# A change to a kernel

A Trainium2 kernel in Tile. Each change is traced through the code before it is run; then its result is given, and at the end why.

## The inputs

From the reference program:

~~~python
D_MODEL = 2048
BATCH = 1
SEQ = 256
DEPTH = 2
CHUNK = 64
Q_BLOCK = 128
N_MIXERS = 2
N_A = (DEPTH + 1) // 2
N_B = DEPTH // 2
SB_HEADS = 16
SB_HEAD_DIM = D_MODEL // SB_HEADS
SB_IN = 3 * SB_HEADS * SB_HEAD_DIM
DSA_HEADS = 16
DSA_KV_HEADS = 4
DSA_GROUP = DSA_HEADS // DSA_KV_HEADS
DSA_HEAD_DIM = D_MODEL // DSA_HEADS
IDX_HEADS = 16
IDX_HEAD_DIM = 64
IDX_TOPK_MAX = 256
DSA_SIZES = (DSA_HEADS * DSA_HEAD_DIM,
             DSA_KV_HEADS * DSA_HEAD_DIM,
             DSA_KV_HEADS * DSA_HEAD_DIM,
             IDX_HEADS * IDX_HEAD_DIM,
             IDX_HEAD_DIM,
             IDX_HEADS)
DSA_IN = sum(DSA_SIZES)
REL_BUCKETS = 32
REL_MAX_DIST = 128
D_FF = 4 * D_MODEL
RMS_EPS = 1e-6
kernel_name = "hybrid_stickbreak_dsa_streaming_trunk"
_drawn_inputs = setup_inputs
def setup_inputs(seed: int = 0) -> dict:
    key = jax.random.key(seed)
    ks = jax.random.split(key, 13)
    f32 = jnp.float32
    d_in = D_MODEL ** -0.5
    return {
        "x": jax.random.normal(ks[0], (BATCH, SEQ, D_MODEL), f32),
        "norm_mix": 1.0 + 0.02 * jax.random.normal(ks[1], (DEPTH, D_MODEL), f32),
        "w_in_a": jax.random.normal(ks[2], (N_A, D_MODEL, SB_IN), f32) * d_in,
        "w_out_a": jax.random.normal(ks[3], (N_A, SB_HEADS * SB_HEAD_DIM, D_MODEL), f32) * (SB_HEADS * SB_HEAD_DIM) ** -0.5,
        "w_in_b": jax.random.normal(ks[4], (N_B, D_MODEL, DSA_IN), f32) * d_in,
        "w_out_b": jax.random.normal(ks[5], (N_B, DSA_HEADS * DSA_HEAD_DIM, D_MODEL), f32) * (DSA_HEADS * DSA_HEAD_DIM) ** -0.5,
        "q_norm_b": 1.0 + 0.02 * jax.random.normal(ks[6], (N_B, DSA_HEAD_DIM), f32),
        "k_norm_b": 1.0 + 0.02 * jax.random.normal(ks[7], (N_B, DSA_HEAD_DIM), f32),
        "rel_bias": 0.5 * jax.random.normal(ks[8], (DSA_HEADS, REL_BUCKETS), f32),
        "norm_mlp": 1.0 + 0.02 * jax.random.normal(ks[9], (DEPTH, D_MODEL), f32),
        "w_up": jax.random.normal(ks[10], (DEPTH, D_MODEL, D_FF), f32) * d_in,
        "w_down": jax.random.normal(ks[11], (DEPTH, D_FF, D_MODEL), f32) * D_FF ** -0.5,
    }
def setup_inputs(seed=0):
    import zlib
    import numpy as np
    out = dict(_drawn_inputs(seed))
    spreads = {}
    factors = {'q_norm_b': 8.0, 'k_norm_b': 8.0}
    for name, (base, spread) in spreads.items():
        noise = np.random.default_rng([zlib.crc32(name.encode()), seed]).standard_normal(out[name].shape)
        drawn = base * np.exp(spread * noise) if base else spread * noise
        out[name] = __import__('jax').numpy.asarray(drawn.astype(out[name].dtype))
    for name, factor in factors.items():
        out[name] = (out[name] * factor).astype(out[name].dtype)
    return out
~~~

## The kernel

This version passes the check below. Parts that the changes do not touch are left out, as marked.

~~~python
import collections
from contextlib import ExitStack
import concourse.bass as bass
import concourse.tile as tile
from concourse import mybir
from concourse.masks import make_identity
from concourse._compat import with_exitstack
F32 = mybir.dt.float32
F32R = mybir.dt.float32r
BF16 = mybir.dt.bfloat16
AF = mybir.ActivationFunctionType
OP = mybir.AluOpType
AX = mybir.AxisListType
PSUM = bass.MemoryType.PSUM
P = 128
D = 2048
S = 256
KT = D // P
HEADS = 16
KV = 4
GRP = HEADS // KV
IDX_D = 64
FF = 4 * D
CHUNK = 64
TOPK = 64
EPS = 1e-6
SCALE = P ** -0.5
NEG = -1e38
TAKEN = -3e38
OFF = -1e30
BUCKET_FROM = list(range(8)) + [8, 12, 16, 23, 32, 46, 64, 91]
REL = 383
WT = 1024
KB = WT // 512
QB = KT // KB
RAW = 6
NEAR = 5
ORDER = "s1a . s1b s5a . s5b s6a s6b . s7a s7b s3a s3b . s2a s4a s2b s4b G0 G1 G2 G3"
DEEP = 3
ADD = lambda p, s: True
LEAD = 2
FRONT = 3
PINNED = 24
WARM = 8
SEVEN = {"a": (0, 2), "b": (1, 3)}
INNER = {"a": (0, 1), "b": (2, 3)}
STEPS = ((37, 42, 42, 44, 45, 48, 50, 59, 59),
         (45, 46, 50, 52, 52, 57, 57, 68, 68),
         (59, 61, 61, 65, 66, 79, 85, 97, 105),
         (67, 73, 75, 79, 86, 89, 90, 107, 113),
         (87, 88, 88, 90, 91, 104, 105, 117, 117),
         (92, 95, 97, 103, 106, 109, 110, 121, 121),
         (107, 112, 114, 115, 116, 118, 118, 124, 124),
# ... lines 54 to 59 stand in the diff
    "mixer": ("G0 H0 s1 G1 s3 H1 G2 s6 H2 s5 G3 s7 H3 s2 G4 H4 s4 G5 H5", dict(
        T1a=1, T2a=3, T3a=5, T4a=11, P1=5, P6=7, P5=10, P7=11)),
    "mixer2": ("G0 H0 s1a s1b s3a s5a G1 H1 s6a s3b s5b G2 s6b s2b s2a H2 s4a s4b s7a s7b G3 H3", dict(
        T1a=1, T2a=4, T3a=5, T4a=13, T1b=3, T2b=8, T3b=11, T4b=13, P1=3, P6=12, P5=17, P7=19)),
}
class Item:
    def __init__(self, src, a, b, mm):
        self.src, self.a, self.b, self.mm, self.post = src, a, b, mm, []
        self.form, self.early, self.alone, self.raw = None, [], False, None
        self.name, self.mms = "", 6 * KB
class Step:
    def __init__(self, eng, cost, f, after, before, takes, uses):
        self.eng, self.cost, self.f, self.after = eng, cost, f, list(after)
        self.before, self.takes, self.uses = list(before), takes, list(uses)
        self.next, self.end, self.slot, self.soon = [], None, None, False
        for kind, other in self.after:
            if kind == "step":
                other.next.append(self)
class Room:
    def __init__(self, ring):
        self.ring, self.users = ring, []
class Plan:
    A, V, MM = 0.965, 1.135, 0.2267
    LAT = {"A": 1.5, "V": 2.0, "S": 2.0, "P": 3.0, "PE": 0.5}
    SURE = 3.0
    CALM = 3.0
    ISSUE = {"S": 0.33, "P": 1.2}
    AHEAD = {"A": 1.2, "V": 2.0}
    def __init__(self, items, lead, bufs, raw):
        self.items, self.lead, self.bufs, self.raw = items, lead, bufs, raw
        self.steps, self.hold, self.busy = [], [], collections.defaultdict(list)
        self.start = self.deep = 0
    def step(self, eng, cost, f, after=(), before=(), takes=None, uses=()):
        s = Step(eng, cost, f, after, before, takes, uses)
        for room in s.uses:
            room.users.append(s)
        if takes is not None:
            takes.users.append(s)
        self.steps.append(s)
        return s
    def run(self, start, rings, extra=16):
        items, lead = self.items, self.lead
        n = len(items)
        at = {id(it): i for i, it in enumerate(items)}
        cost = [it.mms * self.MM + sum(c for e, c in self.busy[i] if e == "PE")
                for i, it in enumerate(items)] + [12 * self.MM] * extra
        ideal = [0.0]
        for c in cost:
            ideal.append(ideal[-1] + c)
# ... lines 109 to 128 left out
        free = {"A": ideal[start], "V": ideal[start], "S": ideal[start], "P": ideal[start], "D": ideal[start]}
        slots = {ring: [(-1.0, None)] * k for ring, k in rings.items()}
# ... lines 131 to 136 left out
        self.held = {index(a): index(b) for a, b in self.hold}
# ... lines 138 to 156 left out
        def room_free(room):
            k = min(range(len(slots[room.ring])), key=lambda k: slot_time(room.ring, k))
            t = slot_time(room.ring, k)
            return k, t
        def slot_time(ring, k):
            t, room = slots[ring][k]
            if room is None:
                return t
            if any(u.end is None for u in room.users):
                return 1e9
            return max(u.end for u in room.users)
# ... lines 168 to 195 left out
        def place(s, i, t):
# ... lines 197 to 207 left out
            out[i].append(s)
            todo.remove(s)
        for i in range(start, n + extra):
            target = min(n, i + lead + 1)
            while split_to < target:
# ... lines 213 to 230 left out
                free["A"] = hi[j] = max(free["A"], r, f) + self.A
                free["V"] = lo[j] = max(free["V"], hi[j]) + self.V
                split_to += 1
            if i + 2 >= n:
                free["A"] = max(free["A"], pe) + self.A
                free["V"] = max(free["V"], free["A"]) + self.V
# ... lines 237 to 266 left out
            for eng, c in self.busy[i]:
                if eng != "PE":
                    free[eng] = max(free[eng], pe) + c
            more = True
            while more:
                more = False
                for s in todo[:60]:
# ... lines 274 to 279 left out
                    else:
                        b = max(free[s.eng], t)
                        nxt = pe + sum(cost[i + 1:i + 1 + lead])
                        room = nxt - (self.V + (self.A if s.eng == "A" else 0)) - b - s.cost
                        soon = [c for k in range(i + 1, i + lead + 1) for e, c in self.busy[k]
                                if e == s.eng]
                        room -= sum(soon) + (self.CALM if soon else 0.0)
# ... lines 287 to 290 left out
                        if not must and (room < self.AHEAD[s.eng] or idle > 0.4
                                         and b > pe or b < landed_at + self.SURE):
                            continue
                        if must and room < -6.0:
# ... lines 295 to 310 left out
def trunk(ctx, tc, x, x_t, gains_t, w_in_a, w_out_a, w_in_b, w_in_b_end, w_out_b, rel_bias, w_up, w_down, out):
# ... lines 312 to 314 left out
    wpool = ctx.enter_context(tc.tile_pool(name="wpool", bufs=3))
    tmp = ctx.enter_context(tc.tile_pool(name="tmp", bufs=2))
# ... lines 317 to 325 left out
    def copy(o, i, scale=1.0):
        pin(act.activation(o, i, AF.Copy, scale=scale))
# ... lines 328 to 336 left out
    def load_xT(n, js=(0, 1)):
        if n % 2 == 0 and 0 in js:
            staged[n // 2] = tmp.tile([P, 4, S], F32, name="jx", bufs=3)
# ... lines 340 to 345 left out
    room = tmp.tile([P, 2 * P], F32, name="junk", bufs=1)
    onesf, trif = room[:, :P], room[:, P:]
# ... lines 348 to 361 left out
    def prep_first(n, after=None):
        r = staged[n // 2][:, 2 * (n % 2):2 * (n % 2) + 2]
        for j in range(2):
            kt = 2 * n + j
            g = gains[:, kt:kt + 1]
            copy(xT[:, kt, 0, :], r[:, j, :], scale=g)
# ... lines 368 to 374 left out
    def later(n, f, *a):
        due[clock[0] + n].append(lambda: f(*a))
    def turned(parts, whole=False):
        n = sum(part.shape[1] // P for part in parts)
        y = tmp.tile([P, 8, P], F32, name="jx", bufs=3)[:, :n, :]
        m = 0
        for part in parts:
# ... lines 382 to 395 left out
    def to_features(parts, place, then, wait=0):
        y = turned(parts)
# ... lines 398 to 405 left out
    def any_tile():
        return tmp.tile([P, 8, P], F32, name="jx", bufs=3)
# ... lines 408 to 422 left out
    def block_room(z):
        return z.rearrange("p (j h) e -> p j (h e)", j=KB)
# ... lines 425 to 442 left out
    def turn(c, col, wait, squares=0):
        parts, high, low = turn_steps(c, col)
        y = y_view(any_tile())
        for t in range(2):
            turn_in(y, 4 * t, parts[t], lambda ins: None)
# ... lines 448 to 479 left out
    def row_scale():
        m = tmp.tile([P, 2], F32, name="rs_m", bufs=1)
        dve.tensor_reduce(m, ss, axis=AX.X, op=OP.add)
# ... lines 483 to 492 left out
    def high_first(wh, wl, tokens=2):
        for parts in (((0, wh), (1, wh)), ((0, wl),)):
            for t in range(tokens):
                for j in range(KB):
                    for part, wx in parts:
                        yield (t, j, part, wx, wx is wh and (j, part) == (0, 0),
                               wx is wl and j == KB - 1)
    def tokens_out(items, key, w, r0, c0, lhs, q, done, alone=False):
        def first(wh, wl):
            acc = accp.tile([P, 2, 512], F32, name="acc")
            accs[key] = [acc[:, t, :] for t in range(2)]
            L = lhs()
# ... lines 505 to 521 left out
        if q == QB - 1 and done is not None:
            it.post.append(lambda: done(accs.pop(key)))
        items.append(it)
# ... lines 525 to 534 left out
    def side_by_side(n, parts, m=2, late=0, turns=False):
        rest = [(g, q) for g in range(m) for q in range(parts - late, parts)]
        return ([(g, q) for q in range(parts - late) for g in range(m)]
                + (sorted(rest, key=lambda gq: gq[::-1]) if turns else rest)
                + [(g, q) for g in range(m, n) for q in range(parts)])
    def out_proj(items, w, L, next_col, m, alone=False):
        for g, q in side_by_side(4, QB, m, 2, alone):
            tokens_out(items, ("wo", g), w, 0, 512 * g, L, q,
                       lambda acc, g=g: add_residual(g, next_col, acc, wait=2 * g if g < m else 0),
                       alone=alone)
    def places():
        hooks = collections.defaultdict(list)
        def at(i, f, *a):
            hooks[i].append(lambda: f(*a))
        return hooks, at
    def sums(at, where, src, s, a, b, n=0):
        st = {}
# ... lines 552 to 570 left out
        for i, step in zip(where, (whole, four, high, low)):
            at(i, step)
    def seven_products(items, at, sec, w, r0, cols, left, role, S, last=False):
# ... lines 574 to 641 left out
        def one_set(n):
            qa, qb = SEVEN[n]
            room = sec[n]
# ... lines 645 to 648 left out
            def load_y():
                keep(nc.sync.dma_start(room["Y"], block(1, qa)))
            def t1():
                room["X"] = room["new X"]()
                keep(dve.tensor_sub(room["X"], room["Y"], raw("s1")))
            def t2():
                keep(dve.tensor_sub(room["Z"], raw("s3"), room["X"]))
            def t3():
                keep(dve.tensor_sub(room["Y"], raw("s3"), room["Y"]))
            def t4():
                keep(dve.tensor_sub(room["Z"], raw("s2"), room["Z"]))
            for name, lhs, src, *to in (
                    ("s1", own(qa, 0), block(0, qa)), ("s2", own(qb, 0), block(0, qb), (0, 0)),
                    ("s3", summed(3), block(1, qb), (1, 0)), ("s4", own(qb, 1), "Z", (0, 1)),
                    ("s5", summed(0), "X"), ("s6", summed(1), "Z"), ("s7", summed(2), "Y")):
                seven[name + n] = seventh(name + n, lhs, src, *to)
            items[max(base - 8, room.get("read", 0) + 1)].early.append(load_y)
            room["read"] = base + order.index("s7" + n) - LEAD
# ... lines 667 to 670 left out
        for name in order:
            it = seven[name] if name in seven else plain("GH".index(name[0]), int(name[1]))
            it.alone = True
            items.append(it)
# ... lines 675 to 678 left out
    class Weave:
        def __init__(self, items, deep=DEEP):
            self.items = items
            self.plan = Plan(items, deep, DEEP + 1, RAW)
            self.room = {n: {} for n in "ab"}
            self.make = {n: {} for n in "ab"}
# ... lines 685 to 688 left out
        def new(self, s, name):
            if name in self.make[s]:
                self.room[s][name] = self.make[s][name]()
            return self.room[s][name]
        def order(self, pairs, tail, names=ORDER):
            for p in pairs:
                for name in names.split():
                    if name != ".":
                        self.add(p, name)
                    elif tail:
                        self.items.append(tail.pop(0))
                tail += [p.by[f"H{i}"] for i in range(4)]
            self.items.extend(tail)
        def spread(self, steps):
            for i, more in steps.items():
                self.fixed[i] += [s.f for s in more]
            for i in sorted(self.fixed):
                past = i - len(self.items) + 1
                if past <= 0:
                    self.items[i].post += self.fixed[i]
                    continue
                for f in self.fixed[i]:
                    self.items[-1].post.append(lambda past=past, f=f: later(past, f))
        def go_around(self, part, cost, last, read_after, before_next, ring="y"):
            y, z = Room(ring), Room("jx")
# ... lines 714 to 722 left out
            a = self.plan.step("V", cost, turn, last, before_next, takes=y)
# ... lines 724 to 726 left out
        def border(self, c, next_col, a, by=99):
            n = len(self.items)
            parts, high, low = turn_steps(c, next_col)
            def squares():
                for t in range(2):
                    junk = tmp.tile([P, 512], BF16, name="junk", bufs=1)
                    keep(act.activation(junk, parts[t], AF.Square, accum_out=ss[:, t, c:c + 1]))
            b, z_in, z = self.go_around(lambda: [(4 * t, parts[t]) for t in range(2)], 1.2,
                                        after(a), [], [], "jx")
            self.plan.step("A", 1.5, squares, after(a), [("mm", n + 5)])
            h = self.plan.step("A", 1.6, lambda: high(by_token(z.tile)), after(z_in), uses=[z])
            self.plan.step("V", 2.0, lambda: low(by_token(z.tile)), after(h), [("mm", n + min(4 * c, by))],
                           uses=[z])
        def out_columns(self, w, left, S, src, ready, free, rooms, order, next_col):
            items, plan = self.items, self.plan
            plan.start, plan.deep = len(items) - 1, len(items) + 9
            for g, q in side_by_side(2, QB, 2, 2):
                tokens_out(items, ("wo", g), w, 0, 512 * g, left, q, None, alone=True)
            rest = items[-4:]
            del items[-4:]
            p = Pair(self, w, 0, [1024, 1536], left, S)
            self.order([p], rest[:], order)
            def since(i):
                return [("done", items[i])] if i is not None and i > plan.start else []
            names = {"s5": "X", "s7": "Y", "s4": "Z"}
            p.rooms_free = lambda s, name: since(rooms.get(s + names[name]))
            def into(c, acc):
                for t in range(2):
                    xc = xs[:, t, c * 512:(c + 1) * 512]
                    keep(dve.tensor_add(xc, acc[t], xc))
            def of_pair(c):
                o = getattr(p, "GH"[c])
                into(2 + c, [o[:, t, :] for t in range(2)])
            outs = [plan.step("V", 1.4, lambda g=g: into(g, accs.pop(("wo", g))),
                              [("done", rest[2 * g + 1])]) for g in range(2)]
            for g in range(2):
                self.border(g, next_col, outs[g], 1)
            p.bank_free = lambda: after(outs[0])
            for i, s in enumerate("ab"):
                self.sums_from(lambda i=i: src(i), since(ready[s]), since(free.get(s)),
                               [("mm", p.by["s5" + s])], lambda part, s=s: S(s, part))
            self.sets_of(p, None)
            self.seeds(p, None)
            self.border(2, next_col, plan.step("V", 1.4, lambda: of_pair(0), ends(p, "G")), 3)
            def last():
                of_pair(1)
                turn(3, next_col, 0, 4)
            self.fixed[len(items) - 1].append(last)
        def sets_of(self, p, prior):
            plan = self.plan
            for s in p.sets:
                R, (qa, qb) = self.room[s], INNER[s]
                by_dma = self.by_dma(p, s)
                by = {k[:2]: v for k, v in p.by.items() if k[0] == "s" and k[2] == s}
                def load_y(s=s, qa=qa):
                    keep(nc.sync.dma_start(self.new(s, "Y"), p.block(1, qa)))
                def t1(s=s, R=R, by=by):
                    keep(dve.tensor_add(self.new(s, "X"), R["Y"], raws_at[id(by["s1"])]))
                def t2(s=s, R=R, by=by):
                    keep(dve.tensor_add(self.new(s, "Z"), R["X"], raws_at[id(by["s3"])]))
                def t3(R=R, qb=qb, by=by, by_dma=by_dma):
                    if by_dma:
                        keep(pool.dma_start(R["Y"], p.block(1, qb), accum_op=OP.add))
                    else:
                        keep(dve.tensor_add(R["Y"], R["Y"], raws_at[id(by["s3"])]))
                def t4(R=R, by=by):
                    keep(dve.tensor_add(R["Z"], R["Z"], raws_at[id(by["s2"])]))
# ... lines 794 to 798 left out
                one = plan.step("V", Plan.V, t1, after(y) + [("raw", by["s1"])] + free("s5"),
                                [("split", by["s5"])])
                two = plan.step("V", Plan.V, t2, after(one) + [("raw", by["s3"])] + free("s4"),
# ... lines 802 to 804 left out
                else:
                    plan.step("V", Plan.V, t3, after(one) + [("raw", by["s3"])],
                              [("split", by["s7"])])
                plan.step("V", Plan.V, t4, after(two) + [("split", by["s6"]), ("raw", by["s2"])],
                          [("split", by["s4"])])
        def seeds(self, p, prior):
# ... lines 811 to 813 left out
            def second():
                p.two = self.copy()
                keep(act.activation(p.two, p.G[:, 1, :], AF.Copy))
            def third():
                p.three = self.copy()
# ... lines 819 to 827 left out
            plan.step("A", 0.5, first, done(p, "s1" + last), needs("s6a", "s2a"))
            a = plan.step("A", 0.5, second, done(p, "s6" + last) + before, needs("s7a"))
            b = plan.step("A", 0.5, third, done(p, "s7" + last) + before, needs("s2a"))
            a = plan.step("V", 0.6, fourth, done(p, "s5" + last) + after(a) + p.bank_free(),
                          needs("s3a"))
            b = plan.step("V", 0.6, fifth, after(a, b) + done(p, "s3" + last), needs("H0"))
            p.seed = [a, b]
        def sums_of(self, a, last, first, z, place):
# ... lines 836 to 842 left out
            def parts():
                return a(), *(place(part).rearrange("p (t k) (a i) -> p t k a i", t=2, a=4)
                              for part in range(2))
            def high():
                r, h, l = parts()
                keep(act.activation(h, r, AF.Copy))
            def low():
                r, h, l = parts()
                keep(dve.tensor_sub(l, r, h.bitcast(F32)))
            b = plan.step("V", 1.36, four, last, uses=[z])
            b = plan.step("A", 0.96, high, after(b), uses=[z])
            plan.step("V", Plan.V, low, after(b), first, uses=[z])
        def sums_from(self, src, ready, free, first, place):
            t, plan = {}, self.plan
            z = Room("jx")
# ... lines 858 to 863 left out
            b = plan.step("V", Plan.V, whole, ready, takes=z)
# ... lines 865 to 876 left out
    class Pair:
        def __init__(self, weave, w, r0, cols, left, S, sets="ab", last=False):
            self.weave, self.w, self.r0, self.cols, self.left = weave, w, r0, cols, left
# ... lines 880 to 884 left out
            for s in sets:
                for name, lhs, src, to in (
                        ("s1", self.own(INNER[s][0], 0), self.block(0, INNER[s][0]), ("G", 1)),
                        ("s5", self.sum(s, 3), "X", None), ("s6", self.sum(s, 0), "Z", ("G", 1)),
                        ("s3", self.sum(s, 1), self.block(1, INNER[s][1]), ("H", 0)),
                        ("s7", self.sum(s, 2), "Y", ("G", 1)),
                        ("s2", self.own(INNER[s][1], 0), self.block(0, INNER[s][1]), ("G", 0)),
                        ("s4", self.own(INNER[s][1], 1), "Z", ("G", 1))):
# ... lines 893 to 902 left out
        def product(self, name, s, lhs, src, to):
# ... lines 904 to 915 left out
            if isinstance(src, str):
                it.form = lambda: self.weave.room[s][src]
# ... lines 918 to 943 left out
    def mlp(l, next_col):
        items = []
        weave = Weave(items)
        plan, room, fixed = weave.plan, weave.room, weave.fixed
        weave.by_dma = ADD
        weave.copy = lambda: sec["pool"].tile([P, 512], F32, name="U", bufs=2)
        weave.y_tile = lambda: sec["pool"].tile([P, 8, P], F32, name="y", bufs=1)
        sec = {}
        def begin(pl):
            sec["pool"] = pl
            sec["Sx"] = pl.tile([P, 2, 2, 4 * KB, P], F32R, name="half", bufs=3)
            for n in "ab":
                sec["Sh", n] = pl.tile([P, 2, 4 * KB, P], F32R, name="S" + n, bufs=1)
                for name in "XYZ":
                    room[n][name] = pl.tile([P, KB, 512], F32, name=name + n, bufs=1)
# ... lines 959 to 964 left out
        def pair(up, f, n, last=False):
            first = 2048 * f if up else 0
            p = Pair(weave, w_up[l] if up else w_down[l], 0 if up else 2048 * f,
# ... lines 968 to 976 left out
        for f in range(3):
            pairs.append(pair(True, f + 1, 0))
# ... lines 979 to 984 left out
        for i in range(5):
            weave.add(up0, f"G{i}", f"H{i}")
        weave.add(up0, "G5", "G6", "G7")
        weave.order(pairs, [up0.by[f"H{i}"] for i in range(5, QB)])
        def must_free(p, c):
            k = pairs.index(p) if p in pairs else -1
            if c == "G":
                return [("mm", pairs[k + 1].by["s3a"])] if k + 1 < len(pairs) else []
            return [("mm", pairs[k + 2].by["s1a"])] if k + 2 < len(pairs) else []
        def up_out(p):
            f, n = p.f, p.n
            for c in range(2):
# ... lines 997 to 999 left out
                if n == 0:
                    s = "ab"[c]
                    hold = (done(ups[3, 1], "G3") if f == 3 else done(prior, "s4a")) if prior else []
                    first = [("mm", below.by["s1" + s])]
                else:
                    hold = (done(pairs[pairs.index(prior) + 1], "s5a") if f < 3 else
                            done(prior, "s4a")) if prior else []
                    first = [("mm", below.by["G0" if c == 0 else "G2"])]
                def part(p=p, col=col):
                    return [(0, getattr(p, col).rearrange("p t e -> p (t e)"))]
                a, z_in, z = weave.go_around(part, 1.16, ends(p, col), hold, must_free(p, col))
# ... lines 1011 to 1015 left out
                def parts(z=z, k=k, f=f):
                    half = sec["half", f, k // 2]
                    hT = half[:, 4 * (k % 2):4 * (k % 2) + 4].rearrange(
                        "p k i (t q) -> p i t k q", t=2)
                    return (by_token(z.tile), *(hT[:, i].rearrange("p t k (a i) -> p t k a i", a=4)
                                                for i in range(2)))
                def high(parts=parts, f=f, k=k):
# ... lines 1023 to 1025 left out
                    r, h, l = parts()
                    keep(act.activation(h, r, AF.Copy))
                def low(parts=parts):
                    r, h, l = parts()
                    keep(dve.tensor_sub(l, r, h.bitcast(F32)))
                r = plan.step("A", 0.96, relu, after(z_in), uses=[z])
                r = plan.step("A", 0.96, square, after(r), uses=[z])
                free = []
                if prior is not None:
                    free = (done(prior, "s2b", "s4b") if n == 0 or f == 3 else
                            done(prior, "H3"))
                    if f == 3 and n == 0:
                        free = done(ups[3, 1], "H3", "s7b")
                h = plan.step("A", 0.96, high, after(r) + free, uses=[z])
                r = plan.step("V", Plan.V, low, after(h), first, uses=[z])
                if n == 0:
                    s_free = done(prior, "s3" + s, "s7" + s) if prior else []
                    weave.sums_of(lambda z=z: by_token(z.tile), after(r) + s_free,
                            [("mm", below.by["s5" + s])], z, lambda part, s=s: sec["Sh", s][:, part])
        def last_column():
            z = Room("jx")
# ... lines 1047 to 1050 left out
            b = plan.step("A", 1.6, lambda: handed["high"](by_token(z.tile)), after(b), uses=[z])
            plan.step("V", 2.1, lambda: handed["low"](by_token(z.tile)), after(b),
                      [("mm", up0.by["G6"])], uses=[z])
        def down_out(p):
            for c in range(2):
# ... lines 1056 to 1063 left out
                def finish(p=p, col=col, g=g):
                    acc = getattr(p, col)
                    parts = [acc[:, 0, :256], acc[:, 0, 256:], acc[:, 1, :256], acc[:, 1, 256:]]
                    if p.last and col == "H":
                        parts[2:] = [p.late[:, i, :256] for i in range(2)]
                    for n, part in enumerate(parts):
# ... lines 1070 to 1072 left out
                if p.last and c == 1:
                    fixed[len(items) - 2].append(lambda p=p: [
                        add_out(1, 3, i, p.H[:, 1, 256 * i:256 * i + 256]) for i in range(2)])
                    fixed[len(items) - 1].append(finish)
                    continue
                a = plan.step("V", 2.0 if final else 1.32, finish if final else into, ends(p, col),
# ... lines 1079 to 1082 left out
                weave.border(g, next_col, a)
# ... lines 1084 to 1094 left out
        for i, s in enumerate("ab"):
            weave.sums_from(lambda i=i: xT[:, 4 * i:4 * i + 4], done(up0, f"G{2 * i}"), [], [("mm", pairs[0].by["s5" + s])],
                            lambda part, i=i: sec["Sx"][:, i, part])
        up_out(up0)
        for prior, p in zip([up0] + pairs, pairs):
# ... lines 1100 to 1102 left out
            weave.sets_of(p, prior if prior.sets else None)
            weave.seeds(p, prior)
            (up_out if p.up else down_out)(p)
        fixed[10].append(stats)
        if next_col is not None:
            fixed[BIAS].append(
                lambda: bias_rows(sec["pool"].tile([P, 512 + REL], F32, name="rows", bufs=1)))
            for n in range(HEADS):
                fixed[BIAS + 14 + 2 * n].append(lambda n=n: bias_spread(n))
        weave.spread(plan.run(4, {"jx": 3, "y": 1}))
        return items, begin, plan
    def mixer_a():
        items = []
        weave = Weave(items)
        st = {}
        sec = {"a": {}, "b": {}}
        hooks, at = places()
        class Heads:
            def __getitem__(self, key):
                p, k, part, ts = key
                k = int(k)
                if k >= HEADS // 2:
                    return st["oT", 2][p, k - HEADS // 2, part, ts]
                return st["oT", k // 4][p, k % 4, part, ts]
        def begin(pl):
            st["pool"] = pl
            sec["S", "a"] = mk([P, 2, 4 * KB, P], "S", F32R, bufs=1)
            sec["S", "b"] = mk([P, 2, 4 * KB, P], "oTb", F32R, bufs=1)
            st["vs", 0] = mk([P, 2, D // 2], "vsa", bufs=1)
            two = mk([P, 4, 512], "vsb", bufs=1)
            st["oT", 0] = mk([P, HEADS // 4, 2, S], "oTa", F32R, bufs=1)
            room = mk([P, 8, 512], "oTc", bufs=1)
            sec["E"] = room[:, :4]
            sec["a"].update({
                "Y": room[:, 4:6], "Z": room[:, 6:8],
                "new X": lambda: any_tile().rearrange("p (j h) e -> p j (h e)", j=KB)})
            sec["b"].update({"Y": two[:, :2], "Z": two[:, 2:], "new X": sec["a"]["new X"]})
        def second_half():
            del sec["E"]
            sec["a"].clear()
            st["oT", 2] = mk([P, HEADS // 2, 2, S], "oTc", F32R, bufs=1)
        def values(n):
            if ("vs", n // 2) not in st:
                st["vs", n // 2] = mk([P, 2, D // 2], "vsb", bufs=1)
            return st["vs", n // 2][:, :, 512 * (n % 2):512 * (n % 2) + 512]
        def mk(shape, name, dt=F32, bufs=2):
            return st["pool"].tile(shape, dt, name=name, bufs=bufs)
        def scaled(which):
            return st["rsq"] if which == "q" else rs
        def turning(which, n, source, i):
# ... lines 1153 to 1156 left out
            def read():
                st[which, n] = mk([P, 8, P], "qk", bufs=3)
# ... lines 1159 to 1161 left out
        def single(which, n, i):
            def out():
                acc = accs.pop((which, n))
                r = None if which == "v" else tmp.tile([P, 2, 512], F32, name="jx", bufs=3)
# ... lines 1166 to 1189 left out
        def z_mm(hp):
# ... lines 1191 to 1198 left out
            z, e = st["z", hp], st["e", hp] = mk([P, 768], "z"), mk([P, 768], "e", bufs=1)
            keep(act.activation(z, acc.rearrange("p a b -> p (a b)")[:, :768], AF.Copy))
            keep(act.activation(e, z, AF.Abs))
        def log_step(hp):
            e = st["e", hp]
            keep(act.activation(e, e, AF.Exp, scale=-1.0))
            keep(act.activation(e, e, AF.Ln, bias=1.0))
# ... lines 1206 to 1214 left out
        def sp_high(hp):
            st["sph", hp] = mk([P, 768], "sph", F32R)
            keep(act.activation(st["sph", hp], st["e", hp], AF.Copy))
        def sp_low(hp):
            st["spl", hp] = mk([P, 768], "spl", F32R)
# ... lines 1220 to 1231 left out
        def a_step(hp):
            a = st["a", hp] = mk([P, 768], "a")
# ... lines 1234 to 1237 left out
        def o_mm(hp):
            if hp == HEADS // 8:
                st["oT", 1] = mk([P, HEADS // 4, 2, S], "oTb", F32R, bufs=1)
# ... lines 1241 to 1251 left out
        def of_pair(hp, part):
            part_of, k = (2, 2 * hp - 8) if hp >= 4 else (hp // 2, 2 * hp % 4)
            return st["oT", part_of][:, k:k + 2, part, :]
# ... lines 1255 to 1263 left out
        def out_rooms(heads):
            S = {}
            def half(i):
                def make():
                    if "two" not in S:
                        S["two"] = mk([P, 4, 512], "vsb", bufs=1)
                    return S["two"][:, 2 * i:2 * i + 2]
                return make
            def parts(s, part):
                if s == "a":
                    return sec["S", "a"][:, part]
                if s not in S:
                    S[s] = mk([P, 2, 4 * KB, P], "vsa", F32R, bufs=1)
                return S[s][:, part]
            weave.make["a"] = {name: lambda: block_room(mk([P, 8, P], "qk", bufs=3)) for name in "XYZ"}
            weave.make["b"] = {"X": half(0), "Y": lambda: block_room(mk([P, 8, P], "Yb", bufs=1)),
                               "Z": half(1)}
            weave.copy = lambda: mk([P, 768], "z")[:, :512]
            for hp, where in enumerate(STEPS):
                for i, work in zip(where, ATTENTION):
                    weave.plan.busy[i] += work
            weave.out_columns(
                w_out_a, lambda: heads, parts, lambda i: st["oT", i], dict(zip("ab", OUT_SUMS)), {},
                {"aX": STEPS[7][0], "aZ": STEPS[7][0], "bX": STEPS[7][7], "bZ": STEPS[7][7]}, ORDER, 32)
# ... lines 1288 to 1299 left out
                    group(*groups[0], q)
                single(*groups[0], len(items) - 1)
        for n in range(1, 8):
            at(FRONT * n - 3, prep_first, n)
        for c in range(4):
            at(2 * c, load_x, 512 * c, 512 * c + 512)
        for n, i in enumerate((3, 4, 6, 7, 8, 10, 11, 12)):
            at(i, square, n // 2, n % 2)
        at(FRONT * QB - 5, stats)
        for n, i in enumerate((13, 15)):
            sums(at, range(i, i + 4), lambda: xT, lambda n=n: sec["S", "ab"[n]],
                 lambda: sec["E"][:, 0:2],
                 lambda: sec["E"][:, 2:4].rearrange("p c (s e) -> p (c s) e", e=P), n)
        heads = Heads()
        out_rooms(heads)
        for hp, where in enumerate(STEPS):
            for i, f in zip(where, (z_mm, log_step, plus_step, sp_high, sp_low, tail_mm, a_step,
                                    o_mm, o_low)):
                at(i, f, hp)
        for i in sorted(hooks):
            items[i].post += hooks[i]
        weave.spread(weave.plan.run(weave.plan.start, {"jx": 3}))
        return items, begin, weave.plan
    bv_d = drp.tile([HEADS, P, REL], F32, name="bv_d")
    bias = {}
    def bias_rows(room):
        rb, bv = room[:, :32], room[:, 512:512 + REL]
        keep(nc.scalar.dma_start(
            rb, rel_bias.unsqueeze(1).to_broadcast([HEADS, P // HEADS, 32])))
        for k, (lo, hi) in enumerate(zip(BUCKET_FROM, BUCKET_FROM[1:] + [256])):
            pool.tensor_copy(bv[:, 256 - hi:256 - lo], rb[:, k:k + 1].to_broadcast([P, hi - lo]))
            lo, hi = max(lo, 1), min(hi, 128)
            if lo < hi:
                pool.tensor_copy(bv[:, 255 + lo:255 + hi],
                                 rb[:, 16 + k:17 + k].to_broadcast([P, hi - lo]))
        bias["rows"] = bv
    def bias_spread(n):
        to = bv_d.rearrange("h (r q) d -> (h r) q d", r=P // HEADS)[:, n, :]
# ... lines 1338 to 1343 stand in the diff
        def begin(pl):
            st["pool"] = pl
            st["oT"] = mk([P, HEADS, 2, S], "oT", F32R)
            st["qiT"] = mk([P, 2, 8, P], "w8")
            st["kiT"] = mk([P, S], "kiT")
            st["wi"] = mk([P, 2, HEADS], "wi")
            st["sc"] = mk([P, 384], "sc")
            st["mask"] = mk([P, 384], "mask")
            st["kT"] = mk([P, KV, S], "kT")
            st["vh"] = mk([P, 2, 512], "vh", F32R)
            st["vl"] = mk([P, 2, 512], "vl", F32R)
            st["gqk"] = mk([P, 1], "gqk")
            dve.tensor_mul(st["gqk"], gains[:, 64:65], gains[:, 65:66])
        TOKS = (slice(0, P), slice(P, 384))
        def stats():
            row_scale()
            st["RS"] = mk([P, S], "RS")
            row_scale_wide(st["RS"])
        def qi_done(s, acc):
            to_features(acc, lambda: st["qiT"][:, s], None)
        def ki_part(q):
            def mm(wh, wl):
                if q == 0:
                    accs["ki"] = accp.tile([P, 2, 512], F32, name="acc")
                acc = accs["ki"]
                for j in range(8):
                    k = 8 * q + j
                    pe.matmul(acc[:80, 0, :], wh[:, j, :], xT[:, k, :, :], start=(k == 0), stop=False)
                    pe.matmul(acc[:80, 0, 0:S], wl[:, j, :], xT[:, k, 0, :], start=False,
                              stop=(k == KT - 1))
            return Item(w_in_b_end[q].rearrange("p (a c) -> p a c", a=8), 8, 80, mm)
        def ki_done():
            acc = accs.pop("ki")
            c = tmp.tile([P, S], F32, name="kc", bufs=1)
            u = tmp.tile([P, S], F32, name="ku", bufs=1)
            copy(c[:80, :], acc[:80, 0, S:])
            dve.tensor_add(u[:80, :], acc[:80, 0, :S], c[:80, :])
            kiT = st["kiT"]
# ... lines 1382 to 1394 left out
        def score_step(m):
# ... lines 1396 to 1403 left out
            rl = mk([P, 2, 384], "rl")
            act.activation(rl, ps[:, :, :384], AF.Relu)
            for i in range(2):
                h, r = 2 * m + i, rl[:, i, :]
# ... lines 1408 to 1417 left out
        def top_step():
            for cs in TOKS:
                m8 = mk([P, 8], "m8", bufs=2)
# ... lines 1421 to 1425 left out
        def bias_load(n):
            b = st["bias", n] = mk([P, GRP, 384], "bias", bufs=2)
# ... lines 1428 to 1431 left out
        def bias_mask(n, h):
            b = st["bias", n][:, h:h + 2]
            keep(
                dve.tensor_tensor(b, b, st["mask"].unsqueeze(1).to_broadcast([P, 2, 384]), op=OP.add))
        def normed(acc):
            r = mk([P, 2, GRP, P], "nr")
# ... lines 1438 to 1452 left out
        def k_done(acc):
            r = normed(acc)
            def scaled(z):
                keep(act.activation(st["kT"].rearrange("p n (t q) -> p t n q", t=2),
# ... lines 1457 to 1459 left out
        def q_tile(n):
            st["qT", n] = mk([P, 8, P], "qTb")
# ... lines 1462 to 1469 left out
        def q_turn(n):
            r, qT = st.pop("qn"), q_tile(n)
            for t in range(2):
# ... lines 1473 to 1475 left out
                copy(qT[:, GRP * t:GRP * (t + 1), :], ps)
        def v_done(acc):
            for t in range(2):
                copy(st["vh"][:, t, :], acc[t], scale=rs[:, t:t + 1])
# ... lines 1480 to 1483 left out
        def logits_step(n):
            qT, kT, b = st.pop(("qT", n)), st["kT"], st.pop(("bias", n))
            l = mk([P, GRP * 384], "w8")
# ... lines 1487 to 1489 left out
            for t, lo, hi in ((0, 0, GRP), (1, 0, GRP // 2), (1, GRP // 2, GRP)):
# ... lines 1491 to 1493 left out
                for h in range(lo, hi):
                    pe.matmul(ps[:, h - lo, :], qT[:, GRP * t + h, :], kT[:, n, 0:w],
                              start=True, stop=True)
                dve.scalar_tensor_tensor(lt[:, hs], ps, SCALE, b[:, hs, cs], op0=OP.mult, op1=OP.add)
                dve.tensor_reduce(mx[:, t, hs], lt[:, hs], axis=AX.X, op=OP.max, negate=True)
                for h in range(lo, hi):
                    act.activation(lt[:, h], lt[:, h], AF.Exp, bias=mx[:, t, h:h + 1],
                                   accum_out=sm[:, t, h:h + 1])
                dve.reciprocal(sm[:, t, hs], sm[:, t, hs])
                dve.tensor_mul(lt[:, hs], lt[:, hs],
                               sm[:, t, hs].unsqueeze(2).to_broadcast([P, hi - lo, w]))
        def turn_step(n):
            l = st.pop(("p", n))
            if n < 2:
                def low():
                    ph, pl = st["pT", n]
                    keep(dve.tensor_sub(pl, pl.bitcast(F32), ph.bitcast(F32)))
                def high(z):
                    ph, pl = st["pT", n]
                    keep(act.activation(ph, pl.bitcast(F32), AF.Copy))
                    later(1, low)
                def first():
                    st["pT", n] = mk([P, 12, P], "ph", F32R), mk([P, 12, P], "pl", F32R)
                    return st["pT", n][1].bitcast(F32)[:, :4]
                to_features([l[:, :512]], first, None)
                to_features([l[:, 512:1024], l[:, 1024:]],
                            lambda: st["pT", n][1].bitcast(F32)[:, 4:], high)
                return
            ph, pl = st["pT", n] = [mk([P, 12, P], name, F32R) for name in ("ph", "pl")]
            for c in range(3):
                ps = auxp.tile([P, GRP, P], F32, name="aux")
                for h in range(GRP):
                    k = P * h if c == 0 else 512 + 256 * h + P * (c - 1)
                    pe.transpose(ps[:, h, :], l[:, k:k + P], ident)
                copy(by_keys(ph, c), ps)
                dve.tensor_sub(by_keys(pl, c), ps, by_keys(ph, c).bitcast(F32))
        def o_step(n):
            ph, pl = st.pop(("pT", n))
            vh, vl, oT = st["vh"], st["vl"], st["oT"]
            ns = slice(n * P, (n + 1) * P)
            for t, parts in ((0, ((0, 0),)), (1, ((0, 1), (1, 2)))):
                ps = auxp.tile([P, GRP, P], F32, name="aux")
                flat = ps.rearrange("p h t -> p (h t)")
                for i, (s, c) in enumerate(parts):
                    last = i == len(parts) - 1
                    pe.matmul(flat, vh[:, s, ns], by_keys(ph, c), start=(i == 0), stop=False)
                    pe.matmul(flat, vh[:, s, ns], by_keys(pl, c), start=False, stop=False)
                    pe.matmul(flat, vl[:, s, ns], by_keys(ph, c), start=False, stop=last)
# ... lines 1542 to 1547 stand in the diff
        items[10].post.append(stats)
        items += [ki_part(0), ki_part(1)]
        items[-1].post.append(ki_done)
        k0 = len(items)
        for q in range(QB):
            tokens_out(items, "k", w_in_b, 0, 2048, lambda: xT, q, k_done)
        for n in (0, 1, 2, "v", 3):
            for q in range(QB):
                if n == "v":
                    tokens_out(items, "v", w_in_b, 0, 2560, lambda: xT, q, v_done)
# ... lines 1558 to 1564 stand in the diff
        for m, d in enumerate((6, 6, 8, 8, 10, 10, 12, 12)):
            at(k0 + d, score_step, m)
        at(k0 + 13, admit)
        for r in range(TOPK // 8):
            at(k0 + 14 + r // 2, top_step)
        at(k0 + 18, mask_step)
        for n, j in enumerate((34, 42, 50, 58)):
            at(j, bias_load, n)
# ... lines 1573 to 1583 stand in the diff
    n = 0
    for its, begin, *far in sections:
        first[n], sizes[n] = begin, len(its)
        if far:
            plans[n] = far[0]
        n += len(its)
    parts = {}
    def parts_of(i):
        return [slice(0, 1), slice(1, KB)] if i < LEAD else [slice(0, items[i].a)]
    def load(i):
        if i < len(items) and items[i].src is not None:
            it = items[i]
            raws[i] = wpool.tile([P, WT], F32, name="wraw", bufs=RAW)[:, :it.a * it.b].rearrange(
                "p (a b) -> p a b", a=it.a)
            raws_at[id(it)] = raws[i]
            for a in parts_of(i):
                pin(nc.sync.dma_start(raws[i][:, a], it.src[:, a]))
                if i == 0 and a.start == 0:
                    load_xT(0, (1,))
            if i % FRONT == 2 and i < 7 * FRONT:
                load_xT(i // FRONT + 1)
    def split(i, a=slice(None)):
        if i < len(items):
            it = items[i]
            raw = raws[i] if it.form is None else it.form()
            if it.form is None and a.stop in (None, it.a):
                raws.pop(i)
            if i not in parts:
                parts[i] = [wpool.tile([P, WT], F32R, name=name, bufs=DEEP + 1)[:, :it.a * it.b].rearrange(
                    "p (a b) -> p a b", a=it.a) for name in ("wh", "wl")]
            wh, wl = parts[i]
            order = keep if it.alone else pin
            order(act.activation(wh[:, a], raw[:, a], AF.Copy))
            order(dve.tensor_sub(wl[:, a], raw[:, a], wh[:, a].bitcast(F32)))
            it.raw = raw
    upto = {"split": LEAD, "load": LEAD + NEAR}
    def ahead(i):
        sec = max(n for n in first if n <= i)
        end = sec + sizes[sec]
# ... lines 1623 to 1647 left out
    for i, it in enumerate(items):
# ... lines 1649 to 1659 left out
        it.mm(*parts.pop(i))
# ... lines 1661 to 1665 left out
_INS = ["x", "x_t", "gains_t", "w_in_a", "w_out_a", "w_in_b", "w_in_b_end", "w_out_b", "rel_bias", "w_up", "w_down"]
_OUTS = [((1, 256, 2048), "float32")]
def kernel(**inputs):
# ... lines 1669 to 1684 left out
    for name in ("w_in_a", "w_out_a", "w_in_b", "w_out_b"):
# ... lines 1686 to 1689 left out
    for name in _INS:
        a = np.ascontiguousarray(inputs[name])
        arrays[f"in_{name}_dram"] = a
        args.append(nc.dram_tensor(f"in_{name}_dram", a.shape, mybir.dt.from_np(a.dtype),
                                   kind="ExternalInput").ap())
    for i, (shape, dtype) in enumerate(_OUTS):
        args.append(nc.dram_tensor(f"out_{i}_dram", shape, mybir.dt.from_np(np.dtype(dtype)),
# ... lines 1697 to 1701 left out
~~~

## The check

Each version is built for the chip and then run in the instruction-level simulator with its race detector on. The run must end, and the outputs must be finite and agree with the reference within bounds. A version can fail by a data race, a semaphore race, a deadlock, NaN or inf, wrong values, a read of memory that it has not written, or a refusal by the build. The simulator fills memory that was never written with NaN and refuses most reads of bytes that still belong to an earlier tile. Tile gives a tile its slot at its first write; tiles of one tag take their slots in the order in which the code first writes them, while other ready work may be reordered; a deadlock over slots is found when the kernel is built.

## Change 1, to the kernel above

~~~diff
--- before.py
+++ after.py
@@ -54,6 +54,7 @@
          (116, 116, 116, 117, 120, 121, 123, 125, 125))
 ATTENTION = ([("PE", 1.3), ("A", 1.5)], [("A", 1.5)], [("V", 0.9)], [("A", 0.75)], [("V", 0.85)],
              [("PE", 1.2)], [("V", 0.9), ("A", 0.75)], [("PE", 1.3), ("A", 0.55)], [("V", 0.6)])
+ORDER_B = "s1a s1b s5a . s5b . s6a s6b . s7a s7b . s3a s3b s2a s4a s2b s4b G0 G1 G2 G3"
 OUT_SUMS = (118, 119)
 BIAS = 60
 ROLES = {
@@ -1338,6 +1339,7 @@
         keep(nc.scalar.dma_start(to, bias["rows"]))
     def mixer_b():
         items = []
+        weave = Weave(items)
         st = {}
         def mk(shape, name, dt=F32, bufs=1):
             return st["pool"].tile(shape, dt, name=name, bufs=bufs)
@@ -1542,6 +1544,26 @@
                 oh = oT[:, GRP * n:GRP * (n + 1), 0, t * P:(t + 1) * P]
                 copy(oh, ps)
                 dve.tensor_sub(oT[:, GRP * n:GRP * (n + 1), 1, t * P:(t + 1) * P], ps, oh.bitcast(F32))
+        def out_rooms():
+            S, u = {}, []
+            def parts(s, part):
+                if s not in S:
+                    S[s] = [mk([P, 2, 4 * KB, P], "w8", F32R)[:, i] for i in range(2)] if s == "a" else [
+                        mk([P, 4 * KB, P], "bias", F32R, bufs=2) for i in range(2)]
+                return S[s][part]
+            def copy():
+                u.append(mk([P, 512], "U") if len(u) % 2 else mk([P, 2, 384], "rl").rearrange(
+                    "p a b -> p (a b)")[:, :512])
+                return u[-1]
+            def room(name):
+                return lambda: block_room(mk([P, 8, P], name))
+            weave.make["a"] = {"X": room("kT"), "Y": room("qTb"), "Z": room("ph")}
+            weave.make["b"] = {"X": room("X"), "Y": room("nr"), "Z": room("pl")}
+            weave.copy = copy
+            weave.out_columns(
+                w_out_b, lambda: st["oT"], parts, lambda i: st["oT"][:, 4 * i:4 * i + 4],
+                {"a": 60, "b": 69}, {"a": 76, "b": 71},
+                {"aX": 71, "aY": 71, "aZ": 79, "bX": None, "bY": 68, "bZ": 79}, ORDER_B, 48)
         for s, q in side_by_side(2, QB):
             tokens_out(items, ("qi", s), w_in_b, 0, 3072 + 512 * s, lambda: xT, q,
                        lambda acc, s=s: qi_done(s, acc))
@@ -1558,7 +1580,7 @@
                 else:
                     tokens_out(items, ("q", n), w_in_b, 0, 512 * n, lambda: xT, q,
                                lambda acc, n=n: q_done(n, acc))
-        out_proj(items, w_out_b, lambda: st["oT"], 48, 3)
+        out_rooms()
         def at(i, f, *a):
             items[i].post.append(lambda: f(*a))
         at(k0 + 1, wi_step)
@@ -1573,11 +1595,17 @@
             at(j + 4, bias_mask, n, 0)
             at(j + 6, bias_mask, n, 2)
         at(68, q_turn, 3)
-        for f, where in ((logits_step, (44, 52, 60, 71)), (turn_step, (48, 56, 70, 76)),
-                         (o_step, (60, 69, 73, 79))):
+        for (f, where), work in zip(
+                ((logits_step, (44, 52, 60, 71)), (turn_step, (48, 56, 70, 76)),
+                 (o_step, (60, 69, 73, 79))),
+                ([("PE", 2.2), ("V", 5.3), ("A", 3.5)], [("PE", 1.3), ("A", 1.6), ("V", 1.8)],
+                 [("PE", 2.1), ("A", 1.1), ("V", 1.2)])):
             for n, i in enumerate(where):
                 at(i, f, n)
-        return items, begin
+                weave.plan.busy[i] += work
+        weave.plan.busy[68] += [("PE", 0.9), ("A", 1.1)]
+        weave.spread(weave.plan.run(weave.plan.start, {"jx": 3}))
+        return items, begin, weave.plan
     sections = [mixer_a(), mlp(0, 16), mixer_b(), mlp(1, None)]
     items = [it for sec in sections for it in sec[0]]
     first, sizes, plans = {}, {}, {}
~~~

### Trace

1. The diff, in order.
 - Hunk 1 adds `ORDER_B`: 14 product names, four dots, `G0` to `G3`.
 - Hunk 2 makes a `Weave` in `mixer_b`.
 - Hunk 3 adds `out_rooms`. It reuses tags `w8`, `bias`, `rl`, `kT`, `qTb`, `ph`, `nr`, `pl`; adds tags `X` and `U`; and calls `out_columns` with item indices.
 - Hunk 4 replaces `out_proj` by `out_rooms()`, so the list of output items changes.
 - Hunk 5 keeps the step indices, adds `plan.busy`, runs and spreads the plan, and returns it.

2. Item numbers. `QB` = 16/2 = 8. The `qi` items are 0..15, the two `ki_part` items 16 and 17, and `k0` = 18. The `k` items are 18..25, and the five groups (0, 1, 2, v, 3) are 26..65. The output therefore starts at 66. In `out_columns`, `plan.start = len(items) - 1` gives 65.
 `side_by_side(2, QB, 2, 2)` gives 12 items with q = 0..5 for g = 0, 1, at 66..77, then the rest (0,6), (0,7), (1,6), (1,7). The rest is cut off and fills the four dots. Resulting order: s1a 78, s1b 79, s5a 80, dot 81, s5b 82, dot 83, s6a 84, s6b 85, dot 86, s7a 87, s7b 88, dot 89, s3a 90, s3b 91, s2a 92, s4a 93, s2b 94, s4b 95, G 96..99, H 100..103. Total 104, so every hook up to 79 has an item.

3. Is `oT` written before each new read? Item q covers heads 2q and 2q+1, and `o_step(n)` writes heads 4n to 4n+3 after items 60, 69, 73, 79.
 - First trip: q=0 at 66 reads heads 0 and 1, written at 60.
 - Middle: q=2 at 70 reads heads 4 and 5, written at 69; q=4 at 74 reads heads 8 and 9, written at 73 (the margin is one item).
 - Last: q=6 at 81 reads heads 12 and 13, written at 79.
 With `INNER`, sets a and b cover blocks 0..3, so s1b at 79 reads heads 4 and 5, written at 69. G and H read blocks 4..7 from 96 on. Every read has its writer earlier in the code, so Tile sees the dependency.

4. Sums. The source is `st["oT"][:, 4 * i:4 * i + 4]`, shape [P,4,2,S], the shape mixer_a passes. Ready indices are 60 for a and 69 for b; `since(60)` gives nothing because 60 is not above 65, and `o_step(0)` is already issued. For b, `done` of item 69 is required. The `at` hooks are appended to `post` before `weave.spread`, so at one index `o_step` comes ahead of the plan's step.

5. Could a reused slot be first written while a later line still reads the old tile? That could be a slot deadlock.
 - `w8` (S of a): last reader is `turn_step(3)` at 76, which for n ≥ 2 does `pe.transpose(ps[:, h, :], l[:, k:k + P], ident)` directly. The free index is 76, and the need is s5a at 80.
 - `bias` (S of b, two tiles, two slots): last readers are `logits_step` 2 at 60 and 3 at 71. Free index 71; need s5b at 82.
 - `kT` (aX) and `qTb` (aY): last read in `logits_step(3)` at 71. Both list 71.
 - `nr` (bY): `q_turn(3)` at 68 does `r, qT = st.pop("qn"), q_tile(n)`. That "qn" lies in `nr` is in left-out lines; 68 fits it.
 - `ph` and `pl` (aZ, bZ): last read by `o_step(3)` at 79. Both list 79.
 - bX has its own tag, hence `None`.
 The keys "aX" and so on match `since(rooms.get(s + names[name]))`. The old reader is emitted first in each case.

6. Seeds call `weave.copy` for `p.two` and `p.three`. The first call has len(u)=0 and takes `rl`; the second takes `U`. The last earlier `rl` use is `score_step` at 18+12 = 30. Both copies can live together. Whether the left-out seed lines make a third copy is not visible; mixer_a's tag `z` with two slots serves the same printed calls.

7. Shapes. `kT` held [P,4,256] = 1024 words, `nr` [P,2,4,128] = 1024, `qTb` 1024, `ph` and `pl` 1536; the new tiles are [P,8,P] = 1024 words, and `block_room` turns them into [P,2,512]. S of a is 2048 words, as `qiT` was. S of b is 1024 in slots of 1536. `place(part)` is [P,8,128] for both sets, which fits "p (t k) (a i)". `rl` flattened is 768, cut to 512. S is F32R, written by an `act.activation` copy and a `dve.tensor_sub`. No GpSimd instruction touches PSUM here.

8. Does the space fit? New tags: X 4 KiB and U 2 KiB. Visible mixer_b tiles in KiB: oT 32, w8 8, kiT 1, sc and mask 3, kT 4, vh and vl 8, RS 1, rl 3, bias 12, nr 4, qTb 4, ph and pl 12, about 92; with the new ones about 98. The mlp section, which builds, shows half 48, S 16, X/Y/Z 24, U 4, y 4, rows 3.5, about 99.5. The Trainium skill (the SBUF page) gives about 208 KiB usable per partition. Unprinted tiles keep the full total from being formed, so this remains an open risk.

9. PSUM. An `acc` tile is two banks. At 78 `wo` 0, `wo` 1 and G are live: three, as many as the removed `out_proj(..., 3)` kept. H is seeded in `fourth`, which waits on `p.bank_free()`, the readout of `wo` 0 finished after 83, and must precede s3a at 90. That fits. Attention's tiles printed in `turn_step` and `o_step` come from `auxp`.

10. Seed order under `ORDER_B`: s1b 79 before s6a 84; s6b 85 before s7a 87; s7b 88 before s2a 92; s5b 82 before s3a 90; s3b 91 before H0 100. Product names come in the same sequence as in `ORDER`; only dots moved. t2 needs raw s3a (item 90) before the split of s6a (item 84). Formed products take no raw slot, so the raws in between are dots 86 and 89, then s3a and s3b: four of `RAW` = 6. Room exists.

11. Borders. They write `xT` after `outs`, from 83 on; the last `xT` reader among the projections is item 65. `next_col` is 48 as before, and columns 0..3 are covered by two `border` calls on `outs`, one on G, and `turn(3, ...)`. Pair columns 1024 and 1536 go to `into(2 + c, ...)`, so no column is missed. The loader's use of the new plan stands in left-out lines.

12. Forecast. No printed line shows a fault. The riskiest new access is S of a in `w8`; `{"a": 76, "b": 71}` closes it, since `turn_step(3)` reads that tile directly at 76. The close margin of q=4 at 74 is closed by `o_step(2)` at 73. Remaining doubt lies in unprinted space and in the planner's limits. A pass is expected.

Verdict before the run: it passes the check (chance of passing: 77 in 100).

### Result

The version deadlocked.

~~~text
DeadlockException: Deadlock detected!
Tile wraw_10949 (needed by I-10950, InstDMACopy from kernel.py::1628) is waiting for a slot of tag 'wraw' (without tag= or offset=, a tile's tag is its name) of pool 'wpool' (bufs=6); all of that tag's slots are held by wraw_10721, wraw_10772, wraw_10774, wraw_10796, wraw_10816, wraw_10904.
Tile w8_10862 (needed by I-10885, InstTensorTensor from kernel.py::852) is waiting for a slot of tag 'w8' (without tag= or offset=, a tile's tag is its name) of pool 'section498' (bufs=1); all of that tag's slots are held by w8_10861.
Tile wh_10945 (needed by I-10947, InstActivation from kernel.py::1644) is waiting for a slot of tag 'wh' (without tag= or offset=, a tile's tag is its name) of pool 'wpool' (bufs=4); all of that tag's slots are held by wh_10865, wh_10886, wh_10900, wh_10933.
If the tiles on a line above must be live at the same time, raise bufs= for their tag or give some of them another tag.
  line 1726, in kernel: with tile.TileContext(nc, schedule_with_timeline_sim=True) as tc:
~~~

## Trying a fix

The second line of the message names the fault: `w8_10862` waits at line 852 for the one slot of `w8`, held by `w8_10861`. In `parts`, which change 1 adds, `mk([P, 2, 4 * KB, P], "w8", F32R)[:, i] for i in range(2)` calls `mk` once per i, so two full tiles arise and half of each is used. The step `low` first writes the second, but the first is kept live for the products s5a, s6a, s3a and s7a, which read both parts. Neither can go first. The `wh` and `wraw` lines are likely the queue behind those products. A repair can supply both parts from one tile. Raising `bufs` would spend 8 KiB on unused halves. The `bias` branch also makes two tiles, but has `bufs=2`, so it stays.

~~~diff
--- before.py
+++ after.py
@@ -1549,6 +1549,9 @@
             def parts(s, part):
                 if s not in S:
-                    S[s] = [mk([P, 2, 4 * KB, P], "w8", F32R)[:, i] for i in range(2)] if s == "a" else [
-                        mk([P, 4 * KB, P], "bias", F32R, bufs=2) for i in range(2)]
+                    if s == "a":
+                        both = mk([P, 2, 4 * KB, P], "w8", F32R)
+                        S[s] = [both[:, i] for i in range(2)]
+                    else:
+                        S[s] = [mk([P, 4 * KB, P], "bias", F32R, bufs=2) for i in range(2)]
                 return S[s][part]
             def copy():
~~~

One `w8` tile now holds both parts, 2048 words as `qiT` had, so `low` writes the other half of a tile that already owns the slot. The earlier reader, `turn_step(3)` at item 76, is emitted before it. No space is added. The remaining risk is a second fault that the deadlock hid: another reused tag, the order of the raw tiles, or values from the new output path. The printed indices for those hold, so a pass is likely. Chance of passing: 88 in 100.

The patched version passed the check.

The run confirms that one tile for both halves of set a removes the deadlock and that no second fault lay behind it in this check; the patched version was not run on a chip. The patch cures the fault, adds no order and gives up nothing of the change. That products s5a, s6a, s3a and s7a read both parts rests partly on left-out lines. No other printed place needs mending.

## Why change 1 failed

Tiles of one tag share its `bufs` slots, and tiles live together need as many slots as there are tiles; here the default stands in `def mk(shape, name, dt=F32, bufs=1)`. The cycle closes already in `low`: `dve.tensor_sub(l, r, h.bitcast(F32))` reads the high part while it writes the low part, so the first tile cannot be released before that write. Before the change the printed `w8` tenants, `qiT` and the logits, came one after another.

On a chip. The build stops while the instructions are being ordered, so no program exists and nothing reaches a chip.

The trace in hindsight. Step 5 went wrong. It treated "`w8` (S of a)" as one tile and asked only whether the old reader, `turn_step(3)` at 76, came first. In the next bullet it did count set b, "two tiles, two slots", so the same count for a was at hand.

Step 7 repeats the error: "S of a is 2048 words" is the size of each of two tiles, and half of each goes unused, which is itself a sign. Step 12 then named this very place as the riskiest access and closed it with the index 76, which bears on the previous tenant only.

The printed `mixer_a` shows the sound form: `S[s] = mk([P, 2, 4 * KB, P], "vsa", F32R, bufs=1)` once, then `S[s][:, part]`.

To carry over. When a change builds tiles inside a comprehension or loop, count the tile calls per tag that must be live together and compare with that tag's `bufs`, apart from checking that earlier tenants of the slot are done.
